# A change to a kernel

A Trainium2 kernel in Tile. Each change is traced through the code before it is run; then its result is given, and at the end why.

## The inputs

From the reference program:

~~~python
D_MODEL = 1024
BATCH = 1
SEQ = 1024
DEPTH = 2
DEC_BATCH = 1
DEC_SEQ = 64
PAST_LEN = 512
CHUNK = 64
PLE_DIM = 256
EPS = 1e-6
NEG_INF = -1e30
Q_BLOCK = 128
MLA_HEADS = 8
MLA_NOPE = 64
MLA_ROPE = 32
MLA_V = 64
MLA_Q_RANK = 256
MLA_KV_RANK = 128
MLA_WIDTH = MLA_HEADS * MLA_V
ROPE_THETA = 10000.0
POOL_WINDOWS = (2, 4, 8, 16)
POOL_GROUP_DIM = 64
POOL_WIDTH = 4 * POOL_GROUP_DIM
POOL_HIST = 15
CA_HEADS = 4
CA_HEAD_DIM = 64
CA_WIDTH = CA_HEADS * CA_HEAD_DIM
CA_LEFT_CHUNKS = 8
CA_WINDOW = CA_LEFT_CHUNKS * CHUNK
CA_MAX_REL = 128
N_BRANCH = 3
IN_SIZES = (MLA_Q_RANK, MLA_KV_RANK + MLA_ROPE, MLA_WIDTH, POOL_WIDTH, POOL_WIDTH, 3 * CA_WIDTH, CA_WIDTH, N_BRANCH * D_MODEL)
IN_TOTAL = MLA_Q_RANK + MLA_KV_RANK + MLA_ROPE + MLA_WIDTH + 2 * POOL_WIDTH + 4 * CA_WIDTH + N_BRANCH * D_MODEL
kernel_name = "hybrid_stream_mla_pool_chunkattn_step"
~~~

The reference program's inputs, by name, type and shape:

~~~text
x_prompt: float32 [1, 1024, 1024]
x_sample: float32 [1, 64, 1024]
cache_mla_ckv: float32 [2, 1, 512, 128]
cache_mla_krope: float32 [2, 1, 512, 32]
cache_ca_k: float32 [2, 1, 512, 4, 64]
cache_ca_v: float32 [2, 1, 512, 4, 64]
state_pool: float32 [2, 1, 15, 256]
p_prompt: float32 [2, 1, 1024, 256]
p_sample: float32 [2, 1, 64, 256]
norm_in: float32 [2, 1024]
w_in: float32 [2, 1024, 5536]
mla_q_norm: float32 [2, 256]
mla_w_uq: float32 [2, 256, 768]
mla_kv_norm: float32 [2, 128]
mla_w_ukv: float32 [2, 128, 1024]
mla_qn_nope: float32 [2, 64]
mla_qn_rope: float32 [2, 32]
mla_kn_nope: float32 [2, 64]
mla_kn_rope: float32 [2, 32]
w_o_mla: float32 [2, 512, 1024]
pool_w: float32 [2, 4, 64, 64]
pool_scale: float32 [2, 256]
w_o_pool: float32 [2, 256, 1024]
ca_qn: float32 [2, 64]
ca_kn: float32 [2, 64]
ca_rel_bias: float32 [2, 4, 257]
w_o_ca: float32 [2, 256, 1024]
w_out: float32 [2, 1024, 1024]
ple_norm: float32 [2, 1024]
w_ple_gate: float32 [2, 1024, 1024]
w_ple_proj: float32 [2, 256, 1024]
~~~

## The kernel

This version passes the check below. Parts that the changes do not touch are left out, as marked.

~~~python
from contextlib import ExitStack
import numpy as np
import concourse.bacc as bacc
import concourse.bass as bass
import concourse.tile as tile
from concourse import mybir
from concourse.bass_utils import run_bass_kernel_spmd
F32 = mybir.dt.float32
F32R = mybir.dt.float32r
BF16 = mybir.dt.bfloat16
AF = mybir.ActivationFunctionType
ALU = mybir.AluOpType
AX = mybir.AxisListType
PSUM = bass.MemoryType.PSUM
DRAM = bass.MemoryType.DRAM
L = 2
T = 1088
H = T // 2
C = H // 2
KT = 1600
EPS = 1e-6
NEG = -1e30
Z_HQ, Z_CKV, Z_KR, Z_QC, Z_KC, Z_VC, Z_UB = 0, 2, 3, 4, 6, 8, 10
Z_GA, Z_GB, Z_GC, Z_MIX = 12, 16, 18, 20
NZ = 44
W_ORDER = (0, 4, 1, 5, 2, 6, 3, 7, 8, 9) + tuple(range(10, 22))
# ... lines 27 to 32 stand in the diff
    def __init__(self, src, out, begin=None, mid=None):
        self.src, self.out, self.begin, self.mid = src, out, begin, mid
class K:
    def __init__(self, nc, tc, d):
        self.nc, self.tc, self.d = nc, tc, d
        self.tasks = []
    @staticmethod
    def raw(ap):
        return ap.bitcast(F32) if ap.dtype == F32R else ap
# ... lines 42 to 48 stand in the diff
                return
            try:
# ... lines 51 to 56 stand in the diff
    def hi(self, out, src, e="a"):
        nc = self.nc
        if e == "a":
            nc.scalar.copy(out, src)
        elif e == "v":
            nc.vector.tensor_copy(out, src)
        else:
            nc.gpsimd.tensor_scalar(out, src, 1.0, 1.0, op0=ALU.mult, op1=ALU.mult)
    def lo(self, out, src, hi, e="v"):
        (self.nc.vector if e == "v" else self.nc.gpsimd).tensor_sub(out, src, hi)
    def split(self, src, hi, lo, eh="a", el="v"):
        self.hi(hi, src, eh)
        self.lo(lo, src, hi, el)
    def mm3(self, ps, wh, wl, xh, xl, first=True, last=True):
        mm = self.nc.tensor.matmul
        mm(ps, lhsT=wh, rhs=xh, start=first, stop=False)
        mm(ps, lhsT=wh, rhs=xl, start=False, stop=False)
        mm(ps, lhsT=wl, rhs=xh, start=False, stop=last)
    def pool(self, name, side="left", bufs=1, **kw):
        return self.tc.tile_pool(name=name, bufs=bufs, side=side, reuse_waits="tile", **kw)
    def setup(self, es):
        tc, nc, d = self.tc, self.nc, self.d
        c = es.enter_context(tc.tile_pool(name="const", bufs=1))
        dp = es.enter_context(tc.tile_pool(name="scratch", bufs=1, space=DRAM))
        self.pg = es.enter_context(tc.tile_pool(name="pg", bufs=2, space=PSUM))
        self.pn = es.enter_context(tc.tile_pool(name="pn", bufs=2, space=PSUM))
        self.po = es.enter_context(tc.tile_pool(name="po", bufs=2, space=PSUM))
        self.sw = c.tile([128, NS], F32, name="sw")
        self.ld(self.sw, d["sw"])
        self.gn, self.gh = [], []
        for l in range(L):
            g = c.tile([128, NG], F32, name=f"gn{l}")
            self.ld(g, d["gains"][l])
            gh = c.tile([128, NG], F32, name=f"gh{l}")
            nc.vector.tensor_scalar(gh, g, -0.5, None, op0=ALU.mult)
            nc.vector.tensor_scalar(gh[:, G_CQ:G_CQ + 1], g[:, G_CQ:G_CQ + 1], -0.0625, None, op0=ALU.mult)
            self.gn.append(g)
            self.gh.append(gh)
# ... lines 95 to 98 left out
        self.cp = es.enter_context(tc.tile_pool(name="chain", bufs=3))
# ... lines 100 to 115 left out
        self.cq_d = f("cq", [2, 2, 128, T], F32R)
        self.ck_d = f("ck", [2, 128, KT], F32R)
        self.kr_d = f("kr", [2, 32, KT], F32R)
        self.q_d = f("q", [8, 2, 96, T], F32R)
        self.k_d = f("k", [4, 2, 128, KT], F32R)
        self.qc_d = f("qc", [2, 2, 128, T], F32R)
        self.kc_d = f("kc", [2, 2, 128, KT], F32R)
        self.vc_d = f("vc", [128, 13, 4, 128], F32R)
# ... lines 124 to 128 left out
    def rstd(self, sqs, col, ng, dst, w=T):
        nc = self.nc
        nb = (w + 127) // 128
        n = nb * ng
        ps = self.pn.tile([128, 512], F32, tag="n", name="ms")
        for b in range(nb):
            c0 = min(b * 128, w - 128)
            for i, sq in enumerate(sqs):
                nc.tensor.matmul(ps[:, b * ng:(b + 1) * ng], lhsT=sq[:, c0:c0 + 128], rhs=self.sw[:, col:col + ng],
                                 start=i == 0, stop=i == len(sqs) - 1)
        yield
        ch = self.cp.tile([128, 3, 32], F32, tag="chain", name="chain")
        r0, a, r = (ch[:, i, :n] for i in range(3))
        nc.scalar.activation(r0, ps[:, :n], AF.Abs_reciprocal_sqrt, bias=self.eps)
        nc.vector.tensor_mul(a, r0, r0)
        nc.vector.scalar_tensor_tensor(a, ps[:, :n], EPS, a, op0=ALU.add, op1=ALU.mult)
        nc.vector.scalar_tensor_tensor(r, a, 3.0, r0, op0=ALU.subtract, op1=ALU.mult)
        yield
        pt = self.pn.tile([128, 512], F32, tag="n", name="rT")
        nc.tensor.transpose(pt[:n, :128], r, self.ident)
        rt = self.cp.tile([32, 128], F32, tag="rt", name="rt")
        nc.vector.tensor_copy(rt[:n], pt[:n, :128])
        rd = self.dp.tile([ng, w], F32, name=f"rd{self.nr}")
        self.nr += 1
        m = nb - 1
        self.ld(rd[:, :m * 128].rearrange("g (b c) -> b g c", c=128), rt[:m * ng])
        self.ld(rd[:, m * 128:], rt[m * ng:n, m * 128 - (w - 128):])
        for g in range(ng):
            p = 128 // ng
            self.ld(dst[g * p:(g + 1) * p], rd[g:g + 1].to_broadcast([p, w]))
        yield
    def bop_tiles(self, pool):
        self.bop = {n: tuple(pool.tile([128, 4, H], F32R, name=f"{n}{s}") for s in "hl") for n in BOPS}
    def operand(self, n, f, kbs, eh, el):
        nc = self.nc
        for i, kb in enumerate(kbs):
            b11, b12, b21, b22 = f[kb]
            src = {"B11": b11, "T1": b12, "T2": b22, "B21": b21, "B22": b22, "T3": b11, "T4": b21}[n]
# ... lines 167 to 172 left out
            h, lo = self.bop[n]
            self.split(src, h[:, kb], lo[:, kb], eh[i % len(eh)], el[i % len(el)])
# ... lines 175 to 186 left out
    def quarters(a, b):
        return a[:, :H], a[:, H:], b[:, :H], b[:, H:]
    def gemm_pools(self, es):
        self.wp = es.enter_context(self.pool("wp", self.G))
    def gemm(self, pairs):
        nc, wp = self.nc, self.wp
        raw, wop, tmp = {}, {}, {}
        N = len(pairs)
        LA = 2
        def load(p, kh):
            if p < N:
                r = wp.tile([128, 4, 256], F32, tag="wraw", name="wraw", bufs=self.nraw)
                self.ld(r, pairs[p].src(kh))
                raw[p, kh] = r
        def prep(i):
# ... lines 202 to 204 left out
            a11, a21 = raw[p, 0][:, :, :128], raw[p, 0][:, :, 128:]
            a12, a22 = raw[p, 1][:, :, :128], raw[p, 1][:, :, 128:]
# ... lines 207 to 211 left out
            if n == "S2":
                t("S1", "S1", a21, a22, nc.vector.tensor_add)
                src = t("S2", "S2", tmp["S1"], a11, nc.vector.tensor_sub)
            elif n == "S3":
                src = t("S3", "S3", a11, a21, nc.vector.tensor_sub)
            elif n == "S4":
                src = t("S4", "S3", a12, tmp["S2"], nc.vector.tensor_sub)
            elif n == "S1":
                src = tmp["S1"]
            else:
                src = {"A11": a11, "A12": a12, "A22": a22}[n]
            hl = wp.tile([128, 2, 4, 128], F32R, tag="wop", name="wop", bufs=3)
            self.split(src, hl[:, 0], hl[:, 1], "a", "g" if j in (2, 4, 5) else "v")
# ... lines 225 to 233 left out
        for p, pair in enumerate(pairs):
# ... lines 235 to 238 left out
            for j in range(7):
                hl = wop.pop(p * 7 + j)
                bh, bl = self.bop[BOPS[j]]
                ps = self.pg.tile([128, 2, 512], F32, tag="g", name="g")
# ... lines 243 to 275 left out
    def half(t, ti):
        return t[:, ti * H:(ti + 1) * H].rearrange("p (a c) -> p a c", a=2)
# ... lines 278 to 325 left out
    def w_pairs(self, l, begin):
        nc, d = self.nc, self.d
        gh, zd = self.gh[l], self.z_d[l]
# ... lines 329 to 337 left out
            return S["sp"].tile([128, T], dt, tag=tag, name=name)
        def store_hl(t, dsts, rows=slice(0, 128)):
            h, lo = tmp("hi", "zh", F32R), tmp("lo", "zl", F32R)
# ... lines 341 to 344 left out
        def norm(tiles, col, ng, gcol, dst):
            sqs = []
            for i, t in enumerate(tiles):
                sq = tmp("sq" if i == 0 else "r", "sq")
# ... lines 349 to 372 left out
        ptok, stok = slice(0, 1024), slice(1024, T)
        def keydst(dt, rows=slice(0, 128)):
            return [(dt[0][rows, :1024], dt[1][rows, :1024], ptok), (dt[0][rows, 1536:], dt[1][rows, 1536:], stok)]
        def values(j, t):
            for b0, nb in ((0, 4), (4, 4), (12, 1)):
                ps = self.pn.tile([128, 4, 128], F32, tag="n", name="vt")
                for b in range(nb):
                    c0 = 960 if b0 == 12 else (b0 + b) * 128
                    nc.tensor.transpose(ps[:, b], t[:, c0:c0 + 128], self.ident)
                yield
                h = tmp("hi", "vh", F32R)[:, :1024].rearrange("p (b h c) -> p b h c", b=4, h=2)
                p0 = 64 if b0 == 12 else 0
                if p0:
                    nc.gpsimd.memset(h[:64, :nb].bitcast(F32), 0.0)
                src = ps[p0:, :nb].rearrange("p b (h c) -> p b h c", h=2)
                self.split(src, h[p0:, :nb, :, :64], h[p0:, :nb, :, 64:])
                self.st(self.vc_d[l][:, b0:b0 + nb, 2 * j:2 * j + 2], h[:, :nb])
                yield
        def caches():
            for j in range(2):
                t = tmp("sq", "kcache")
                self.ld(t[:, :512], d["cak_c"][l, j])
                yield
                h, lo = tmp("hi", "zh", F32R), tmp("lo", "zl", F32R)
                self.split(t[:, :512], h[:, :512], lo[:, :512], "a", "g")
                self.st(self.kc_d[l][j, 0][:, 1024:1536], h[:, :512])
                self.st(self.kc_d[l][j, 1][:, 1024:1536], lo[:, :512])
                yield
            t = tmp("sq", "ckvcache")
# ... lines 402 to 404 left out
            h, lo = tmp("hi", "zh", F32R), tmp("lo", "zl", F32R)
            self.split(t[:, :512], h[:, :512], lo[:, :512], "a", "g")
            self.split(t[64:96, 512:1024], h[64:96, 512:1024], lo[64:96, 512:1024], "a", "g")
            for i, x in enumerate((h, lo)):
# ... lines 409 to 411 left out
            t = tmp("sq", "vcache")[:, :1024].rearrange("p (b h c) -> p b h c", b=4, h=4)
            self.ld(t, d["cav_c"][l])
            yield
            for i in range(2):
                h = tmp("hi", "vh", F32R)[:, :1024].rearrange("p (b h c) -> p b h c", b=2, h=4)
                self.split(t[:, 2 * i:2 * i + 2], h[..., :64], h[..., 64:], "a", "g")
                self.st(self.vc_d[l][:, 8 + 2 * i:10 + 2 * i], h)
                yield
        def done(k):
            a, b = z.pop(k), z.pop(k + 1)
            if k == Z_HQ:
                def dst(i, t):
                    store_hl(t, [(self.cq_d[l][0, i], self.cq_d[l][1, i], slice(0, T))])
                self.tasks.append(norm([a, b], S_256, 1, G_Q, dst))
            elif k == Z_CKV:
# ... lines 427 to 429 left out
                def dst2(i, t):
                    self.st(d["krope"][l], t[64:96])
                    store_hl(t, keydst(self.kr_d[l], slice(0, 32)), slice(64, 96))
                self.tasks.append(norm([a], S_128, 1, G_KV, dst1))
                self.tasks.append(norm([b], S_QH, 2, G_KR, dst2))
            elif k in (Z_QC, Z_KC):
                for j, t in enumerate((a, b)):
                    def dst(_, t, j=j):
# ... lines 438 to 440 left out
                        else:
                            store_hl(t, [(self.qc_d[l][j, 0], self.qc_d[l][j, 1], slice(0, T))])
                    self.tasks.append(norm([t], S_64, 2, G_CQ if k == Z_QC else G_CK, dst))
            else:
                for j, t in enumerate((a, b)):
                    if k == Z_VC:
                        self.st(d["cav"][l][j], t)
                        self.tasks.append(values(j, t))
                    else:
                        self.st(zd[k + j], t)
        def out(k, mi, ti, op, ps, sb):
            m = k + mi
            if m not in z:
                z[m] = S["sp"].tile([128, T], F32, tag="z", name="z", bufs=4)
            o = self.half(z[m], ti)
            nc.vector.tensor_tensor(o, sb, ps, op=op)
            nc.gpsimd.tensor_mul(o, o, self.half(self.r, ti))
# ... lines 458 to 463 left out
            if (mi, ti) == (0, 1):
                done(k)
        def pair(i, p):
            return Pair(lambda kh: d["win"][l, p, kh], lambda *a: out(2 * p, *a), start if i == 0 else None,
                        lambda j: self.fill(2))
        return [pair(i, p) for i, p in enumerate(W_ORDER)], lambda: S["es"].close()
    def finish(self, xo, x, m, ti, l, gcol):
        c = slice(ti * H, ti * H + H)
        self.st(xo[m][:, c], x[m][:, c])
        self.sumsq(x[m], (m, ti) in ((0, 0), (4, 1)), ti)
        self.late.append(lambda e="g": self.gain(x[m][:, c], l, gcol, m, e))
    def gains(self, j):
        while len(self.late) > (2 if j < 6 else 3):
# ... lines 477 to 480 left out
    def out_pairs(self, l):
# ... lines 482 to 489 left out
        def out(p, mi, ti, op, ps, sb):
            o = self.half(x[p + 4 * mi], ti)
# ... lines 492 to 494 left out
            self.finish(self.xa_d[l], x, p + 4 * mi, ti, l, G_PLE)
# ... lines 496 to 501 left out
    def ple_pairs(self, l):
# ... lines 503 to 506 left out
        def new(src):
            t = self.xp.tile([128, T], F32, tag="x", name="x", bufs=8)
            self.ld(t, src)
# ... lines 510 to 516 left out
        def out(p, mi, ti, op, ps, sb):
# ... lines 518 to 520 left out
            nc.vector.tensor_mul(t, t, self.half(self.r, ti))
            nc.scalar.activation(t, t, AF.Sigmoid)
            g, o = self.half(pp[m], ti), self.half(x[m], ti)
            nc.vector.tensor_mul(g, g, t)
            nc.gpsimd.tensor_add(o, o, g)
            if last:
                self.st(xo[m][:, ti * H:(ti + 1) * H], x[m][:, ti * H:(ti + 1) * H])
            else:
                self.finish(xo, x, m, ti, l + 1, G_IN)
# ... lines 530 to 549 left out
        return [Pair(lambda kh, p=p: d["wpg"][l, p, kh], lambda *a, p=p: out(p, *a), lambda p=p: begin(p),
                     mid if p == 3 else None) for p in range(4)], next_begin
    def attention(self, units, look=2):
        pv = []
        n = len(units)
        for i in range(n + look + 1):
            t = units[i - look] if look <= i < n + look else None
# ... lines 557 to 563 stand in the diff
                t.transposes(0)
            if i < n:
                units[i].exp()
            if t:
                t.transposes(4)
# ... lines 569 to 597 stand in the diff
        def norm():
            nc.vector.reciprocal(st[:, 3:4], st[:, 2:3])
            nc.gpsimd.tensor_scalar(u.p[:, :n], u.p[:, :n], st[:, 3:4], 1.0, op0=ALU.mult, op1=ALU.mult)
        u.norm = norm
    def unit(self, u, blocks, n, grp, qb, v, o, r0):
# ... lines 603 to 608 stand in the diff
            if samp:
                u.end()
        u.weigh = weigh
    def transp(self, p, bb, cols, grp, samp, half):
        if not bb:
            return
        nc = self.nc
        w = 64 if samp else 128
        o = 0 if samp else 128 * half
        ps = self.pn.tile([128, 4, 128], F32, tag="n", name="pT")
        for j, c0 in enumerate(cols):
            nc.tensor.transpose(ps[:, j], p[:, c0:c0 + 128], self.ident)
        for b in bb:
            if b // 4 not in grp:
                grp[b // 4] = self.sp.tile([128, 4, 2, 256], F32R, tag="PT", name="PT", bufs=4)
            grp.setdefault("have", {}).setdefault(b, set()).add(half)
        j = 0
        while j < len(bb):
            m = min(len(bb) - j, 4 - bb[j] % 4)
            t = grp[bb[j] // 4][:, bb[j] % 4:bb[j] % 4 + m]
            self.split(ps[:, j:j + m, 128 - w:], t[:, :, 0, o:o + w], t[:, :, 1, o:o + w], "a", "v")
            j += m
    def weigh(self, grp, v, o, r0, c0, w):
        nc = self.nc
        have = grp["have"]
        if w == 256:
            for b, hs in have.items():
                if len(hs) == 1:
                    z = 128 * (1 - next(iter(hs)))
                    nc.gpsimd.memset(grp[b // 4][:, b % 4, :, z:z + 128].bitcast(F32), 0.0)
        ps = self.po.tile([128, 512], F32, tag="o", name="pv")
        bl = sorted(have)
        for i, b in enumerate(bl):
            t = grp[b // 4]
# ... lines 643 to 647 left out
        nc.vector.tensor_add(o[r0:r0 + 64, c0:c0 + w], ps[:64, :w], t[:64, :w])
    def gated(self, l, o, gate, i):
        g = self.sp.tile([128, T], F32, tag="gate", name="gate", bufs=1)
# ... lines 651 to 654 left out
    def ca_units(self, l):
        nc, d, sp = self.nc, self.d, self.sp
        hd, ot, vt = {}, {}, {}
        def load(h):
            if h > 3:
                return self.mla_load(0)
            r, j = slice(64 * (h % 2), 64 * (h % 2) + 64), h // 2
# ... lines 662 to 679 stand in the diff
            u = Unit()
            samp = qb == 8
            blocks = list(range(8, 13)) if samp else list(range(max(0, qb - 4), qb + 1))
            n = 576 if samp else 128 * len(blocks)
            nb = 2 if n > 512 else 1
            w = n // nb
            k0 = 1024 if samp else 128 * blocks[0]
            q0 = 960 if samp else 128 * qb
            def o():
                if h // 2 not in ot:
                    ot[h // 2] = sp.tile([128, T], F32, tag="o", name="o", bufs=2)
                return ot[h // 2]
            def end():
                if h % 2:
# ... lines 694 to 712 stand in the diff
                                               op0=ALU.add, scale=1.0, scalar=-3e38, op1=ALU.max, accum_out=st[:, 0:1])
                self.softmax(u, s[:, :n], n, 0, st, 1.0)
            u.scores = scores
            return u
        units = []
        for h in range(4):
            grp = None
            for qb in range(9):
                if qb % 2 == 0:
                    grp = {}
                units.append(unit(h, qb, grp))
        return units
    def mla_load(self, h):
        if h > 7:
            return
        l, sp = self.l, self.sp
        while self.ready["k"] <= h // 2 or self.ready["q"] <= h:
            self.fill()
        j, i = h // 2, h % 2
        t = []
        for n, (a, tag) in enumerate(((T, "Q0"), (T, "Q1"), (KT, "K0"), (KT, "K1"))):
            x = sp.tile([128, a], F32R, tag=tag, name=tag)
            if n < 2:
                self.ld(x[0:96], self.q_d[l][h, n])
            else:
# ... lines 738 to 767 stand in the diff
        scale = float(np.float32(96.0) ** np.float32(-0.5))
        self.l = l
        ot = {}
        class Unit:
            pass
        def unit(h, qb, grp):
            u = Unit()
            samp = qb == 8
            blocks = list(range(8, 13)) if samp else list(range(qb + 1))
            n = 576 if samp else 128 * len(blocks)
            nb = 2 if n > 512 else 1
            w = n // nb
            k0 = 1024 if samp else 0
            q0 = 960 if samp else 128 * qb
            def o():
                if h // 2 not in ot:
                    ot[h // 2] = sp.tile([128, T], F32, tag="o", name="o", bufs=2)
                return ot[h // 2]
            def end():
                if h % 2:
                    j = h // 2
# ... lines 789 to 800 stand in the diff
                for i, (q, k) in enumerate(((qh, kh), (qh, kl), (ql, kh))):
                    for c in range(nb):
                        nc.tensor.matmul(ps[:, c, :ww], lhsT=q[0:96, q0:q0 + 128], rhs=k[0:96, k0 + c * w:k0 + c * w + ww],
                                         start=i == 0, stop=i == 2 and (samp or c < nb - 1))
                if not samp:
                    nc.tensor.matmul(ps[:, nb - 1, w - 64:w], lhsT=self.mq, rhs=self.mk, start=False, stop=True)
                st = sp.tile([128, 4], F32, tag="st", name="st", bufs=4)
                pv = ps[:, :nb, :w]
                nc.vector.tensor_reduce(st[:, 0:1], pv, axis=AX.XY, op=ALU.max)
                self.softmax(u, pv, n, nb, st, scale)
            u.scores = scores
            return u
        units = []
        for h in range(8):
            grp = None
            for qb in range(9):
                if qb % 2 == 0:
                    grp = {}
                units.append(unit(h, qb, grp))
# ... lines 820 to 825 stand in the diff
            s2 = es.enter_context(self.pool("s2e", self.B, 2))
            yield from self.ple_proj(l, s2)
        while self.ready["o"] < 2:
            yield
        with ExitStack() as es:
            s2 = es.enter_context(self.pool("s2b", self.B, 2))
            yield from self.merge_bc(l, s2)
    def keys(self, l, sp):
# ... lines 834 to 840 stand in the diff
            self.ld(ck[i], self.ck_d[l][i])
        yield
        pend = []
        def apply(j, t, r):
            nc.vector.tensor_mul(t, t, r)
            for c in (slice(0, 800), slice(800, KT)):
                h = sp.tile([128, 800], F32R, tag="h", name="kh", bufs=2)
                lo = sp.tile([128, 800], F32R, tag="h", name="kl", bufs=2)
                self.split(t[:, c], h, lo, "a", "g")
                self.ld(self.k_d[l][j, 0][:, c], h)
                self.ld(self.k_d[l][j, 1][:, c], lo)
                yield
# ... lines 853 to 869 stand in the diff
            yield from self.rstd([sq], S_64, 2, r, KT)
            pend = [apply(j, t, r)]
        for f in pend:
            yield from f
    def queries(self, l, sp):
        nc, d = self.nc, self.d
        cq = [sp.tile([128, 2, T], F32R, tag=f"cq{i}", name="cq", bufs=1) for i in range(2)]
        for i in range(2):
            for j in range(2):
                self.ld(cq[i][:, j], self.cq_d[l][i, j])
        gcs = sp.tile([128, T], F32, tag="gcs", name="gcs", bufs=1)
        self.ld(gcs, d["cs"])
        nc.vector.tensor_scalar(gcs, gcs, self.gh[l][:, G_QH:G_QH + 1], None, op0=ALU.mult)
        yield
        pend = []
        def apply(h, t, r):
            nc.gpsimd.tensor_mul(t, t, r)
            rot = sp.tile([128, T], F32, tag="sq", name="rot", bufs=2)
# ... lines 888 to 898 stand in the diff
            yield
        for h in range(8):
            wr = sp.tile([128, 2, 128], F32, tag="wr", name="wr")
# ... lines 902 to 922 stand in the diff
    def pool_branch(self, l, sp):
        nc, d = self.nc, self.d
        zd = self.z_d[l]
        W = 1120
        for j in range(2):
            u = sp.tile([128, W], F32, tag="pu", name="pu")
# ... lines 929 to 935 left out
            g = sp.tile([128, T], F32, tag="pg", name="pgate")
# ... lines 937 to 940 left out
            def dbl(dst, src, s, p0=0):
                nc.gpsimd.tensor_add(dst[p0:, s:], src[p0:, s:], src[p0:, :W - s])
                nc.scalar.copy(dst[p0:, :s], src[p0:, :s])
# ... lines 944 to 958 left out
            nc.vector.scalar_tensor_tensor(pl[:, :1024], b[:, 16:1040], sc, u[:, 16:1040], op0=ALU.mult, op1=ALU.subtract)
            nc.vector.scalar_tensor_tensor(pl[:, 1024:], b[:, 1056:], sc, u[:, 1056:], op0=ALU.mult, op1=ALU.subtract)
# ... lines 961 to 963 left out
            hi = sp.tile([128, T], F32R, tag="ph", name="ph")
            lo = sp.tile([128, T], F32R, tag="plo", name="plo")
            self.split(pl, hi, lo, "a", "g")
            wr = sp.tile([128, 128], F32, tag="pw", name="pw")
            self.ld(wr, d["poolw"][l, j])
            wh = sp.tile([128, 2, 128], F32R, tag="pwh", name="pwh")
            self.split(wr, wh[:, 0], wh[:, 1])
            yield
            yield
            o = sp.tile([128, T], F32, tag="po", name="po")
            for c0, c1 in CH3:
                ps = self.po.tile([128, 512], F32, tag="o", name="pbm")
                self.mm3(ps[:, :c1 - c0], wh[:, 0], wh[:, 1], hi[:, c0:c1], lo[:, c0:c1])
                nc.vector.scalar_tensor_tensor(o[:, c0:c1], ps[:, :c1 - c0], self.gn[l][:, G_PS + j:G_PS + j + 1],
                                               g[:, c0:c1], op0=ALU.mult, op1=ALU.mult)
                yield
            self.ld(self.mbo_d[l][j], o)
    def merge_bc(self, l, sp):
        nc, d = self.nc, self.d
        zd = self.z_d[l]
        for ti in range(2):
            tc_ = slice(ti * H, ti * H + H)
            hl = []
            for j in range(4):
                t = sp.tile([128, H], F32, tag="of", name="of")
                self.ld(t, (self.mbo_d[l][j] if j < 2 else self.o_d[l][j - 2])[:, tc_])
                h = sp.tile([128, H], F32R, tag=f"oh{j}", name="oh", bufs=1)
                lo = sp.tile([128, H], F32R, tag=f"ol{j}", name="ol", bufs=1)
                self.split(t, h, lo, "a", "g")
                hl.append((h, lo))
                yield
            for m in range(8):
                wr = sp.tile([128, 4, 128], F32, tag="wr", name="wr")
                self.ld(wr, d["wbc"][l, m])
                g1 = sp.tile([128, H], F32, tag="g1", name="g1")
                self.ld(g1, zd[Z_MIX + 8 + m][:, tc_])
                g2 = sp.tile([128, H], F32, tag="g2", name="g2")
                self.ld(g2, zd[Z_MIX + 16 + m][:, tc_])
                w = sp.tile([128, 2, 4, 128], F32R, tag="w", name="w")
                self.split(wr, w[:, 0], w[:, 1])
                yield
                for g, b in ((g1, 0), (g2, 2)):
                    for c in range(2):
                        cc = slice(c * C, c * C + C)
                        ps = self.po.tile([128, 512], F32, tag="o", name="mps")
                        for k in (b, b + 1):
                            self.mm3(ps[:, :C], w[:, 0, k], w[:, 1, k], hl[k][0][:, cc], hl[k][1][:, cc], k == b, k == b + 1)
                        nc.vector.tensor_mul(g[:, cc], g[:, cc], ps[:, :C])
# ... lines 1012 to 1014 left out
    def ple_proj(self, l, sp):
        nc, d = self.nc, self.d
        for ti in range(2):
            tc_ = slice(ti * H, ti * H + H)
            hl = []
            for j in range(2):
                t = sp.tile([128, H], F32, tag="of", name="pf")
                self.ld(t, d["p"][l, j][:, tc_])
                h = sp.tile([128, H], F32R, tag=f"oh{j}", name="ph", bufs=1)
                lo = sp.tile([128, H], F32R, tag=f"ol{j}", name="pl", bufs=1)
                self.split(t, h, lo, "a", "g")
                hl.append((h, lo))
                yield
            for m in range(8):
                wr = sp.tile([128, 2, 128], F32, tag="wr", name="wr")
                self.ld(wr, d["wpp"][l, m])
                w = sp.tile([128, 2, 2, 128], F32R, tag="w", name="w")
                self.split(wr, w[:, 0], w[:, 1])
                o = sp.tile([128, H], F32, tag="g1", name="o")
                yield
                for c in range(2):
                    cc = slice(c * C, c * C + C)
                    ps = self.po.tile([128, 512], F32, tag="o", name="pps")
                    for k in range(2):
                        self.mm3(ps[:, :C], w[:, 0, k], w[:, 1, k], hl[k][0][:, cc], hl[k][1][:, cc], k == 0, k == 1)
                    nc.scalar.copy(o[:, cc], ps[:, :C])
                yield
                self.ld(self.pp_d[l][m][:, tc_], o)
    def last_pair(self, l):
        self.mg = ExitStack()
        self.mg.enter_context(self.pool("pad", self.B)).tile([128, 1024], F32, name="pad")
        op = self.mg.enter_context(self.pool("ohl", self.B))
        hl = []
        for j in range(4):
            h = op.tile([128, T], F32R, name=f"oh{j}")
            lo = op.tile([128, T], F32R, name=f"ol{j}")
            if j < 3:
                t = self.sp.tile([128, T], F32, tag="of", name="of", bufs=1)
# ... lines 1053 to 1055 left out
            self.split(t, h, lo, "a", "v")
            hl.append((h, lo))
        return hl
    def merge(self, l, hl):
        nc, d = self.nc, self.d
        zd = self.z_d[l]
        sp = self.mg.enter_context(self.pool("mg", self.B, 2))
        f = {}
        tl = {}
        def load(m):
            wr = sp.tile([128, 4, 128], F32, tag="wr", name="wr")
            self.ld(wr, d["woa"][l, m])
# ... lines 1068 to 1072 left out
            self.split(wr, w[:, 0], w[:, 1])
# ... lines 1074 to 1076 left out
        for i, m in enumerate(order):
# ... lines 1078 to 1080 left out
            for ti in range(2):
                ps = self.pg.tile([128, 2, 512], F32, tag="g", name="mps")
                for k in range(4):
                    for c in range(2):
                        cc = slice(ti * H + c * C, ti * H + (c + 1) * C)
                        self.mm3(ps[:, c, :C], w[:, 0, k], w[:, 1, k], hl[k][0][:, cc], hl[k][1][:, cc], k == 0, k == 3)
                nc.vector.tensor_tensor(self.half(g, ti), self.half(g, ti), ps[:, :, :C], op=ALU.mult)
                nc.gpsimd.tensor_add(self.half(mb, ti), self.half(mb, ti), self.half(g, ti))
# ... lines 1089 to 1092 left out
def program(nc, tc, d):
    with ExitStack() as es:
        k = K(nc, tc, d)
        k.setup(es)
        k.late = []
        k.nraw = 2
        bes, ges = ExitStack(), ExitStack()
        def pools():
            k.gemm_pools(ges)
            k.xes = ExitStack()
            k.xp = k.xes.enter_context(k.pool("x", k.G))
        k.B, k.O, k.G = "left", "right", "right"
        k.bop_tiles(bes.enter_context(k.pool("bop", k.B)))
        pools()
        pairs, close = k.w_pairs(0, k.start)
        k.gemm(pairs)
        k.drain()
        for l in range(L):
# ... lines 1111 to 1117 stand in the diff
            k.G = k.B
            k.B, k.O = k.O, k.B
            pools()
            pairs = k.out_pairs(l)
            ple, nb = k.ple_pairs(l)
            pairs += ple
            if l < L - 1:
                w, close = k.w_pairs(l + 1, nb)
# ... lines 1126 to 1133 left out
def pack(i):
# ... lines 1135 to 1151 left out
    qr = f["mla_qn_rope"]
    g[:, :, G_QH] = np.concatenate([f["mla_qn_nope"], qr, rot32(qr)], 1)
    g[:, :, G_KN] = np.concatenate([f["mla_kn_nope"]] * 2, 1)
# ... lines 1155 to 1163 left out
    sw[:64, S_64] = sw[64:, S_64 + 1] = sw[:64, S_QH] = 1.0 / 64
    sw[64:96, S_QH + 1] = 1.0 / 32
# ... lines 1166 to 1208 left out
    bs = np.zeros((L, 4, 128, 576), np.float32)
    bs[:, :, 64:] = rb[:, :, np.clip(kk - qq, -128, 128) + 128]
    o["bias_s"] = bs
# ... lines 1212 to 1214 left out
def unpack(r):
# ... lines 1216 to 1219 left out
    ckv, kr, ck, cv = tok(r["ckv"]), tok(r["krope"]), tok(r["cak"]), tok(r["cav"])
    pool = lambda a: ca(a.reshape(L, 256, 15).transpose(0, 2, 1)[:, None])
    return (ca(y[None, :1024]), ca(y[None, 1024:]),
            ca(ckv[:, :, :1024]), ca(kr[:, :, :1024]), ca(hd(ck[:, :, 512:1024])), ca(hd(cv[:, :, 512:1024])), pool(r["poolp"]),
            ca(ckv[:, :, 1024:]), ca(kr[:, :, 1024:]), ca(hd(ck[:, :, 1024:])), ca(hd(cv[:, :, 1024:])), pool(r["pools"]))
# ... lines 1225 to 1234 left out
~~~

## The check

Each version is built for the chip and then run in the instruction-level simulator with its race detector on. The run must end, and the outputs must be finite and agree with the reference within bounds. A version can fail by a data race, a semaphore race, a deadlock, NaN or inf, wrong values, a read of memory that it has not written, or a refusal by the build. The simulator fills memory that was never written with NaN and refuses most reads of bytes that still belong to an earlier tile. Tile gives a tile its slot at its first write; tiles of one tag take their slots in the order in which the code first writes them, while other ready work may be reordered; a deadlock over slots is found when the kernel is built.

## Change 1, to the kernel above

~~~diff
--- before.py
+++ after.py
@@ -27,6 +27,7 @@
 G_IN, G_PLE, G_Q, G_KV, G_KR, G_QH, G_KN, G_CQ, G_CK, G_PS, NG = 0, 8, 16, 18, 19, 20, 21, 22, 23, 24, 26
 S_1024, S_256, S_128, S_64, S_QH, NS = 0, 1, 2, 3, 5, 7
 CH3 = ((0, 364), (364, 728), (728, T))
+RATE_CA, RATE_MLA = 0.3, 0.17
 PROD = ("A11", "S2", "A12", "S3", "S1", "A22", "S4")
 BOPS = ("B11", "T2", "B21", "T3", "T1", "T4", "B22")
 class Pair:
@@ -42,7 +43,7 @@
     def ld(self, out, in_):
         self.nc.sync.dma_start(out=self.raw(out), in_=self.raw(in_))
     def st(self, out, in_):
-        self.nc.gpsimd.dma_start(out=self.raw(out), in_=self.raw(in_))
+        self.nc.sync.dma_start(out=self.raw(out), in_=self.raw(in_))
     def fill(self, n=1):
         for _ in range(n):
             if not self.tasks:
@@ -51,6 +52,11 @@
                 next(self.tasks[0])
             except StopIteration:
                 self.tasks.pop(0)
+    def pace(self, x):
+        self.due += x * self.rate
+        n = int(self.due)
+        self.due -= n
+        self.fill(n)
     def drain(self):
         while self.tasks:
             self.fill()
@@ -557,7 +563,7 @@
             todo, pv = pv, []
             if i < n:
                 units[i].scores()
-                self.fill(self.nfill)
+                self.pace(units[i].work)
             for f in todo:
                 f()
             if t:
@@ -569,29 +575,23 @@
             if i < n:
                 units[i].norm()
             if t:
-                self.fill(self.nfill)
+                self.pace(t.work)
             if t and t.last:
                 pv.append(t.weigh)
     def attn_phase(self, l):
         with ExitStack() as es:
             self.heads = {}
             self.ready = {"k": 0, "q": 0, "o": 0}
-            with self.pool("s2k", self.B, 2) as sk, self.pool("s2q", self.B, 2) as sq:
-                a = [self.keys(l, sk), self.queries(l, sq)]
-                while a:
-                    for g in list(a):
-                        try:
-                            next(g)
-                        except StopIteration:
-                            a.remove(g)
             self.sp = es.enter_context(self.pool("at", self.O, 2))
             self.tasks.append(self.stream2(l))
+            self.due, self.rate = 0, RATE_CA
             self.attention(self.ca_units(l) + self.mla_units(l))
             self.drain()
             return self.last_pair(l)
     def softmax(self, u, s, n, nb, st, scale):
         nc = self.nc
-        u.p = self.sp.tile([128, 1024], F32, tag="P", name="P", bufs=3)
+        if not hasattr(u, "p"):
+            u.p = self.sp.tile([128, 1024], F32, tag="P", name="P", bufs=3)
         v = u.p[:, :n].rearrange("p (a c) -> p a c", a=nb) if nb else u.p[:, :n]
         nc.vector.tensor_scalar(st[:, 1:2], st[:, 0:1], -scale, None, op0=ALU.mult)
         u.exp = lambda: nc.scalar.activation(v, s, AF.Exp, bias=st[:, 1:2], scale=scale, accum_out=st[:, 2:3])
@@ -603,6 +603,7 @@
         samp = qb == 8
         cols = [min(128 * i, n - 128) for i in range(len(blocks))]
         u.last = samp or qb % 2 == 1
+        u.work = len(blocks)
         u.transposes = lambda i: self.transp(u.p, blocks[i:i + 4], cols[i:i + 4], grp, samp, qb % 2)
         def weigh():
             self.weigh(grp, v, o(), r0, 1024 if samp else 256 * (qb // 2), 64 if samp else 256)
@@ -662,18 +663,21 @@
             q = sp.tile([128, T], F32R, tag="Q0", name="Q")
             k1 = sp.tile([128, KT], F32R, tag="K0", name="K1")
             k2 = sp.tile([128, KT], F32R, tag="K1", name="K2")
-            bp = sp.tile([128, 640], F32, tag="bp", name="bp", bufs=1)
-            bs = sp.tile([128, 576], F32, tag="bs", name="bs", bufs=1)
+            bp = sp.tile([128, 640], F32, tag="bp", name="bp")
+            bs = sp.tile([128, 576], F32, tag="bs", name="bs")
             for i, (qr, kk) in enumerate(((slice(0, 64), k1), (slice(64, 128), k2))):
                 self.ld(q[qr], self.qc_d[l][j, i][r])
                 self.ld(kk[0:64], self.kc_d[l][j, i][r])
                 self.ld(kk[64:128], self.kc_d[l][j, i][r])
             self.ld(bp, d["bias_p"][l, h])
             self.ld(bs, d["bias_s"][l, h])
-            if h % 2 == 0:
-                vt[j] = sp.tile([128, 13, 2, 128], F32R, tag="V", name="V", bufs=2)
-                self.ld(vt[j], self.vc_d[l][:, :, h:h + 2])
             hd[h] = (q, k1, k2, bp, bs)
+        def load_v(h):
+            if h > 3:
+                self.vt = {0: self.values(l, 0)}
+                return
+            vt[h] = sp.tile([128, 13, 128], F32R, tag="V", name="V")
+            self.ld(vt[h], self.vc_d[l][:, :, h])
         class Unit:
             pass
         def unit(h, qb, grp):
@@ -694,19 +698,22 @@
                     self.gated(l, ot[h // 2], self.z_d[l][Z_GC + h // 2], h // 2)
                     self.ready["o"] += 1
             u.end = end
-            self.unit(u, blocks, n, grp, qb, lambda b: vt[h // 2][:, b, h % 2], o, 64 * (h % 2))
+            self.unit(u, blocks, n, grp, qb, lambda b: vt[h][:, b], o, 64 * (h % 2))
             def scores():
                 if qb == 0:
                     if h == 0:
                         load(0)
+                        load_v(0)
                     load(h + 1)
+                if qb == 4:
+                    load_v(h + 1)
                 q, k1, k2, bp, bs = hd[h]
                 ps = self.pg.tile([128, 2, 512], F32, tag="g", name="S")
                 for kk in (k1, k2):
                     for c in range(nb):
                         nc.tensor.matmul(ps[:, c, :w], lhsT=q[:, q0:q0 + 128], rhs=kk[:, k0 + c * w:k0 + (c + 1) * w],
                                          start=kk is k1, stop=kk is k2)
-                s = sp.tile([128, 640], F32, tag="s", name="s")
+                s = u.p = sp.tile([128, 1024], F32, tag="P", name="P", bufs=3)
                 st = sp.tile([128, 4], F32, tag="st", name="st", bufs=4)
                 v3 = lambda t: t.rearrange("p (a c) -> p a c", a=nb)
                 nc.vector.tensor_tensor_reduce(out=v3(s[:, :n]), in0=ps[:, :nb, :w], in1=v3(bs if samp else bp[:, 640 - n:]),
@@ -738,30 +745,27 @@
                 self.ld(x[0:64], self.k_d[l][j, n - 2][64 * i:64 * i + 64])
                 self.ld(x[64:96], self.kr_d[l][n - 2])
             t.append(x)
-        if i == 0:
-            self.vt = getattr(self, "vt", {})
-            self.vt[j] = self.values(l, j)
         self.heads[h] = t
-    def values(self, l, j):
+    def values(self, l, h):
         nc, sp = self.nc, self.sp
-        if j == 0:
+        if h == 0:
             self.ckf = sp.tile([128, KT], F32, tag="ckf", name="ckf", bufs=1)
             self.ld(self.ckf[:, :1024], self.d["ckv"][l][:, :1024])
             self.ld(self.ckf[:, 1024:1536], self.d["ckv_c"][l])
             self.ld(self.ckf[:, 1536:], self.d["ckv"][l][:, 1024:])
             self.wv = sp.tile([128, 512], F32, tag="wv", name="wv", bufs=1)
             self.ld(self.wv, self.d["wukv"][l][:, 512:])
-        v = sp.tile([128, 13, 2, 128], F32R, tag="V", name="V", bufs=2)
+        v = sp.tile([128, 13, 128], F32R, tag="V", name="V")
         nc.gpsimd.memset(v[0:64, 12].bitcast(F32), 0.0)
-        for b0, nb in ((0, 4), (4, 4), (8, 4), (12, 1)):
-            ps = self.po.tile([128, 4, 128], F32, tag="o", name="vps")
+        for b0, nb in ((0, 8), (8, 5)):
+            ps = self.po.tile([128, 8, 64], F32, tag="o", name="vps")
             for b in range(nb):
                 c0 = min((b0 + b) * 128, KT - 128)
-                nc.tensor.matmul(ps[:, b], lhsT=self.ckf[:, c0:c0 + 128], rhs=self.wv[:, j * 128:(j + 1) * 128],
+                nc.tensor.matmul(ps[:, b], lhsT=self.ckf[:, c0:c0 + 128], rhs=self.wv[:, h * 64:(h + 1) * 64],
                                  start=True, stop=True)
-            p0 = 64 if b0 == 12 else 0
-            src = ps[p0:, :nb].rearrange("p b (h c) -> p b h c", h=2)
-            self.split(src, v[p0:, b0:b0 + nb, :, :64], v[p0:, b0:b0 + nb, :, 64:])
+            for b1, b2, p0 in ((b0, min(b0 + nb, 12), 0), (12, b0 + nb, 64)):
+                if b1 < b2:
+                    self.split(ps[p0:, b1 - b0:b2 - b0], v[p0:, b1:b2, :64], v[p0:, b1:b2, 64:])
         return v
     def mla_units(self, l):
         nc, d, sp = self.nc, self.d, self.sp
@@ -789,12 +793,14 @@
                     self.gated(l, ot[j], self.z_d[l][Z_GA + j], 2 + j if j < 3 else None)
                     self.oa3 = ot[j]
             u.end = end
-            self.unit(u, blocks, n, grp, qb, lambda b: self.vt[h // 2][:, b, h % 2], o, 64 * (h % 2))
+            self.unit(u, blocks, n, grp, qb, lambda b: self.vt[h][:, b], o, 64 * (h % 2))
             def scores():
-                if qb == 0:
-                    self.nfill = 1
+                if h == 0 and qb == 0:
+                    self.rate = RATE_MLA
                 if qb == 1:
                     self.mla_load(h + 1)
+                if qb == 4 and h < 7:
+                    self.vt[h + 1] = self.values(l, h + 1)
                 qh, ql, kh, kl = self.heads[h]
                 ps = self.pg.tile([128, 2, 512], F32, tag="g", name="S")
                 ww = max(w, 256)
@@ -820,6 +826,10 @@
         return units
     def stream2(self, l):
         with ExitStack() as es:
+            yield from self.keys(l, es.enter_context(self.pool("s2k", self.B, 2)))
+        with ExitStack() as es:
+            yield from self.queries(l, es.enter_context(self.pool("s2q", self.B, 2)))
+        with ExitStack() as es:
             s2 = es.enter_context(self.pool("s2p", self.B, 1))
             yield from self.pool_branch(l, s2)
         with ExitStack() as es:
@@ -834,7 +844,7 @@
         nc, d = self.nc, self.d
         ck = [sp.tile([128, KT], F32R, tag=f"ck{i}", name="ck", bufs=1) for i in range(2)]
         w = sp.tile([128, 2, 512], F32R, tag="w", name="w", bufs=1)
-        wr = sp.tile([128, 512], F32, tag="wr", name="wr", bufs=1)
+        wr = sp.tile([128, 800], F32, tag="h", name="wr", bufs=2)[:, :512]
         self.ld(wr, d["wukv"][l][:, :512])
         self.split(wr, w[:, 0], w[:, 1], "a", "g")
         for i in range(2):
@@ -853,17 +863,16 @@
             self.ready["k"] += 1
         for j in range(4):
             t = sp.tile([128, KT], F32, tag="t", name="kt", bufs=2)
-            sq = sp.tile([128, KT], F32, tag="sq", name="ksq", bufs=2)
+            sq = sp.tile([128, KT], F32, tag="sq", name="ksq", bufs=1)
             m = slice(j * 128, j * 128 + 128)
-            for c0 in (0, 800):
-                ps = self.pg.tile([128, 2, 512], F32, tag="g", name="kps")
-                for c in range(2):
-                    cc = slice(c0 + 400 * c, c0 + 400 * c + 400)
-                    self.mm3(ps[:, c, :400], w[:, 0, m], w[:, 1, m], ck[0][:, cc], ck[1][:, cc])
-                v2 = lambda x: x[:, c0:c0 + 800].rearrange("p (a c) -> p a c", a=2)
-                nc.scalar.activation(v2(sq), ps[:, :, :400], AF.Square)
-                nc.vector.tensor_scalar(v2(t), ps[:, :, :400], self.gh[l][:, G_KN:G_KN + 1], None, op0=ALU.mult)
-                yield
+            for c0 in range(0, KT, 400):
+                ps = self.po.tile([128, 512], F32, tag="o", name="kps")
+                cc = slice(c0, c0 + 400)
+                self.mm3(ps[:, :400], w[:, 0, m], w[:, 1, m], ck[0][:, cc], ck[1][:, cc])
+                nc.scalar.activation(sq[:, cc], ps[:, :400], AF.Square)
+                nc.vector.tensor_scalar(t[:, cc], ps[:, :400], self.gh[l][:, G_KN:G_KN + 1], None, op0=ALU.mult)
+                if c0 == 400 or c0 == 1200:
+                    yield
             for f in pend:
                 yield from f
             r = sp.tile([128, KT], F32, tag="r", name="kr", bufs=2)
@@ -888,11 +897,11 @@
             nc.scalar.copy(rot[64:96], t[96:128])
             yield
             nc.vector.tensor_add(t[64:96], t[64:96], rot[64:96])
-            hi = sp.tile([128, T], F32R, tag="h", name="qh", bufs=3)
+            hi = sp.tile([128, T], F32R, tag="h", name="qh", bufs=2)
             self.hi(hi[:96], t[:96], "a")
             self.ld(self.q_d[l][h, 0], hi[:96])
             yield
-            lo = sp.tile([128, T], F32R, tag="h", name="ql", bufs=3)
+            lo = sp.tile([128, T], F32R, tag="h", name="ql", bufs=2)
             nc.vector.tensor_sub(lo[:96], t[:96], hi[:96])
             self.ld(self.q_d[l][h, 1], lo[:96])
             self.ready["q"] += 1
@@ -902,21 +911,20 @@
             self.ld(wr, d["wuq"][l, h])
             w = sp.tile([128, 2, 2, 128], F32R, tag="w", name="w")
             self.split(wr, w[:, 0], w[:, 1])
-            t = sp.tile([128, T], F32, tag="t", name="qt", bufs=3)
+            t = sp.tile([128, T], F32, tag="t", name="qt", bufs=2)
             sq = sp.tile([128, T], F32, tag="sq", name="qsq", bufs=2)
-            for ti in range(2):
-                ps = self.pg.tile([128, 2, 512], F32, tag="g", name="qps")
-                for c in range(2):
-                    cc = slice(ti * H + c * C, ti * H + c * C + C)
-                    for k in range(2):
-                        self.mm3(ps[:, c, :C], w[:, 0, k], w[:, 1, k], cq[0][:, k, cc], cq[1][:, k, cc], k == 0, k == 1)
-                nc.scalar.activation(self.half(sq, ti), ps[:, :, :C], AF.Square)
-                nc.vector.tensor_mul(self.half(t, ti), ps[:, :, :C], self.half(gcs, ti))
-                yield
-            r = sp.tile([128, T], F32, tag="r", name="qr", bufs=2)
-            yield from self.rstd([sq], S_QH, 2, r)
+            for c0, c1 in CH3:
+                ps = self.po.tile([128, 512], F32, tag="o", name="qps")
+                cc, n = slice(c0, c1), c1 - c0
+                for k in range(2):
+                    self.mm3(ps[:, :n], w[:, 0, k], w[:, 1, k], cq[0][:, k, cc], cq[1][:, k, cc], k == 0, k == 1)
+                nc.scalar.activation(sq[:, cc], ps[:, :n], AF.Square)
+                nc.vector.tensor_mul(t[:, cc], ps[:, :n], gcs[:, cc])
+                yield
             for f in pend:
                 yield from f
+            r = sp.tile([128, T], F32, tag="r", name="qr", bufs=1)
+            yield from self.rstd([sq], S_QH, 2, r)
             pend = [apply(h, t, r)]
         for f in pend:
             yield from f
@@ -1111,7 +1119,6 @@
             close()
             ges.close()
             bes.close()
-            k.nfill = 2
             hl = k.attn_phase(l)
             k.bop_tiles(bes.enter_context(k.pool("bop", k.O)))
             k.merge(l, hl)
~~~

### Trace

1. Inventory, in diff order.
- `RATE_CA, RATE_MLA`: two host floats.
- `st` moves from the gpsimd queue to the sync queue.
- `pace` is new and uses `self.due` and `self.rate`. `attention` calls it with `.work`.
- `attn_phase` drops the up-front run of `keys` and `queries`. They move into `stream2`, in pools "s2k" then "s2q" on side `self.B`, beside "at" on `self.O`.
- `softmax` allocates "P" only if `u.p` is absent. CA `scores` writes its biased scores into a "P" tile and tag "s" goes.
- `bp`, `bs` go from 1 buffer to 2. V goes from `[128,13,2,128]` per head pair to `[128,13,128]` per head, with new load places.
- MLA `values` goes per head, with PSUM tile `[128,8,64]`.
- `keys` and `queries` move from "pg" to "po", with fewer buffers. `wr` joins tag "h", and `rstd` moves after `pend` in `queries`.
- `k.nfill` is removed.

2. Names. Is each new name set before it is read? `self.due, self.rate = 0, RATE_CA` stands before `self.attention(...)`. `u.work = len(blocks)` is set in `K.unit`, which both unit builders call before `scores` can run. `self.l` is set when `mla_units(l)` is evaluated, before `attention` starts. Every printed use of `nfill` is replaced.

3. `st` on SP. Is each store legal in hardware descriptor generation? The DMA page of the Trainium skill ties cast and accumulate to GpSimd. `raw` bitcasts F32R to F32 on both sides, and the printed stores are F32 or F32R with no accumulate. None transposes. The page also says that two DMAs of one queue are not ordered, so a read-back such as `ck_d` or `q_d` needs a completion wait. `ck_d`, `q_d` and `vc_d` are made by the scratch helper, and Tile generates such waits from its record of accesses. `d["ckv"]` is written in the gemm phase and read in `values` at CA head 3; it goes through the same access record. The descriptor limit of 65,535 per engine is far off: the `vc_d` store has at most 128·4·2 runs.

4. Can the tasks fail to reach what attention waits for? `load(4)` at CA h=3, qb=0 calls `mla_load(0)`, which fills while `ready["k"] <= 0` or `ready["q"] <= 0`. `stream2` now runs all of `keys` (k reaches 4), then `queries` (q reaches 8). The `while self.ready["o"] < 2: yield` loop comes later, so an `mla_load` spin never depends on it. For h=7 the condition is q <= 7, and q ends at 8. That loop is met after CA heads 1 and 3 have raised "o" to 2. No generator calls `fill` on itself. If the paces give too few steps, `mla_load` and `drain` supply the rest: CA gives 2·140·0.3 = 84 steps, MLA about 2·328·0.17 = 111.

5. "P" with 3 buffers, now written in `scores`. At trip i=0, P0 is written; at i=1, P1. At i=2, P2 is written in `scores`, then unit 0 is transposed. At i=3, P3 needs P0, whose last transposes were coded in trip 2. A middle trip i=20 needs P17, transposed at 19. At i=36 the first MLA unit writes P in `exp` and needs P33, transposed at 35. Three live tiles fit. The exponential now runs in place: `v = u.p[:, :n]` with `s[:, :n]`, an identical pattern, elementwise on ScalarE. `norm` follows. For n=640 or 576 the written columns cover `cols`, whose last is n-128.

6. V slots, two per tag. CA: V0 comes at trip 0, V1 at trip 4, V2 at trip 13. Head 0's last unit is 8; its `weigh` enters `pv` at trip 10 and runs at trip 11. So V0 is free before trip 13. V3 comes at 22 and needs V1, last weighed at trip 20. MLA V0 comes at trip 31 through `load_v(4)`, needing V2, last used at 29. The following ones keep the nine-trip spacing, and `h < 7` stops the last. CA units read the local `vt[h]`; MLA units read `self.vt[h]`, created as `{0: ...}` and extended at qb=4 of the head before. Nothing replaces the dict while MLA heads need it.

7. Are V's contents right? `self.vc_d[l][:, :, h]` from `[128,13,4,128]` gives `[128,13,128]`, and the writer's index `2*j:2*j+2` makes dimension 2 the head. In `values`, the first pass has b0=0, nb=8: the range (0,8,0) copies `ps[:,0:8]`, and (12,8) is skipped. The second has b0=8, nb=5: (8,12,0) copies `ps[:,0:4]`; (12,13,64) copies `ps[64:,4:5]`. Block 12 uses c0 = min(1536,1472) = 1472, so rows 64 to 127 are tokens 1536 to 1599. Rows 0 to 63 are zeroed by the memset. The weight slice `h*64` matches the old `j*128` plus the half. The PSUM tile is 8·64·4 = 2048 bytes, one bank. Several `start=True` matmuls share it, yet each is a complete group; the PSUM page says such a start clears bits, not data, so earlier columns survive.

8. Q, K, `bp` and `bs` slots. `load(2)` at trip 9 takes head 0's slots, and head 0's last scores were at trip 8. `mla_load(1)` at MLA qb=1 takes the slots of CA head 3, whose scores are finished. All reads precede the new first writes.

9. `keys`. Four pieces of 400 columns cover 1600, each 1600 bytes in one bank and consumed by ScalarE and VectorE before the yield. `sq` with one buffer is read in the first segment of `rstd`, before the next j writes it. `wr` is the first 512 columns of an 800-wide "h" tile and only those are read; it is released after the split, before `kh` and `kl` cycle. "t" and "r" hold j and j-1, two each.

10. `queries`. Could moving `rstd` strand a slot? The sequence of tag "sq" is qsq0, qsq1, rot0, qsq2, rot1. rot0 needs qsq0, read by head 0's `rstd`; qsq2 needs the slot of rot0, read in `apply(0)`, or of qsq1, read by head 1's `rstd` after `pend`. `r` with one buffer: r1 is first written after `apply(0)` multiplied by r0. "t": t2 needs t0, finished in `apply(0)`. "h": hi and lo are live together, exactly two. `CH3` covers 0 to 1088 with at most 364 columns, so `sq`, `t` and `gcs` are complete.

11. PSUM across yields. `ms` stays in one "n" slot over a yield while attention writes pT tiles. Each pT is copied out in its own call, and the reader of `ms` depends on none of them, so no cycle forms. No "po" tile lives over a yield in the new code. The pools total 4+2+2 banks, unchanged.

12. Space. "at", printed tags without the small "st": Q 17,408; K 25,600; bp and bs 9,728; V 13,312; P 12,288; PT 32,768; o 8,704; gate 4,352; ckf and wv 8,448; of 4,352; together 136,960. "s2q": 17,408+4,352+2,048+4,096+8,704·3+4,352 = 58,368; "s2k" is 55,296. The sum is 195,328 of about 212,992, leaving some 17 KB for constants, chain and the unseen weigh temporary. The constants are partly left out, so the total cannot be formed fully. Opposite sides keep pool nesting in order, and each stream pool closes before the next opens.

13. Weighing. No race, slot cycle, unwritten read or wrong index appears. The riskiest new access is the per-head V tile reused at qb=4; `if qb == 4` against the last `weigh` at offset 2 of that head closes it. What remains is SBUF space with partly unseen constants. The forecast is a pass.

Verdict before the run: it passes the check (chance of passing: 84 in 100).

### Result

The version passed the check.

## Why change 1 passed

A near version deadlocked:

~~~text
DeadlockException: Deadlock detected!
Tile V_7109 (needed by I-7110, InstMemset from kernel.py::755) is waiting for a slot of tag 'V' (without tag= or offset=, a tile's tag is its name) of pool 'at' (bufs=2); all of that tag's slots are held by V_6196, V_6675.
Tile gate_8526 (needed by I-8527, InstDMACopy from kernel.py::44) is waiting for a slot of tag 'gate' (without tag= or offset=, a tile's tag is its name) of pool 'at' (bufs=1); all of that tag's slots are held by gate_7707.
[cut]
~~~

From that version to this one:

~~~diff
--- before.py
+++ after.py
@@ -672,7 +672,11 @@
             self.ld(bp, d["bias_p"][l, h])
             self.ld(bs, d["bias_s"][l, h])
+            hd[h] = (q, k1, k2, bp, bs)
+        def load_v(h):
+            if h > 3:
+                self.vt = {0: self.values(l, 0)}
+                return
             vt[h] = sp.tile([128, 13, 128], F32R, tag="V", name="V")
             self.ld(vt[h], self.vc_d[l][:, :, h])
-            hd[h] = (q, k1, k2, bp, bs)
         class Unit:
             pass
@@ -700,5 +704,8 @@
                     if h == 0:
                         load(0)
+                        load_v(0)
                     load(h + 1)
+                if qb == 4:
+                    load_v(h + 1)
                 q, k1, k2, bp, bs = hd[h]
                 ps = self.pg.tile([128, 2, 512], F32, tag="g", name="S")
@@ -739,11 +746,8 @@
                 self.ld(x[64:96], self.kr_d[l][n - 2])
             t.append(x)
-        v = self.values(l, h)
-        self.vt[h] = v
         self.heads[h] = t
     def values(self, l, h):
         nc, sp = self.nc, self.sp
         if h == 0:
-            self.vt = {}
             self.ckf = sp.tile([128, KT], F32, tag="ckf", name="ckf", bufs=1)
             self.ld(self.ckf[:, :1024], self.d["ckv"][l][:, :1024])
@@ -796,4 +800,6 @@
                 if qb == 1:
                     self.mla_load(h + 1)
+                if qb == 4 and h < 7:
+                    self.vt[h + 1] = self.values(l, h + 1)
                 qh, ql, kh, kl = self.heads[h]
                 ps = self.pg.tile([128, 2, 512], F32, tag="g", name="S")
~~~

The tightest place is tag "V", which has two slots. Tile gives slots in written order, so the tile two heads on waits for the last `weigh` of the head whose slot it takes, and it must be first written after that `weigh` where the `weigh` depends on work behind the write.

With `look=2` and `pv` deferred one trip, the last unit of head h-1 (unit 9h-1) is weighed in trip 9h+2. `if qb == 4` puts the next first write in trip 9h+4: V2 in trip 13 against 11, V3 in 22 against 20, and the first MLA V in 31 against 29.

The near version wrote V inside `load(h + 1)` in trip 9h, or inside `mla_load(h + 1)` through `v = self.values(l, h)` in trip 9h+1. Both come before the 9h+2 `weigh` that frees the slot.

The message shows this: V_7109, needed by an `InstMemset`, the one in `values`, waits while V_6196 and V_6675 hold both slots. The code shows a likely way for the cycle to close: `values` takes both slots of PSUM tag "o" for its two `vps` tiles, their copies into V need the V slot, and the `weigh` that would free V needs an "o" slot for `pv`, which is written later. The "gate" wait is then probably a consequence. The message names neither the heads nor the rest of the cycle. The rule is Tile's slot order, from the message and the code.

The trace in hindsight. The forecast was right. Step 6 decided it: it ran the V writes against the deferred `weigh` with the right trips (13 against 11, 22 against 20, 31 against 29).

The 84 and about 111 fill steps, the 136,960, 58,368 and 55,296 byte sums and the eight PSUM banks all recount.

Step 12 could not form the full total because the constants and the `weigh` temporary are left out; the passing build settles that doubt. Step 3 leaned on Tile's access record for DRAM read-backs, with the `ck_d` stores unseen; the simulator pass reports no race for them and proves nothing about the chip.

To carry over. When a tile with two slots changes from one per head pair to one per head in a software-pipelined loop, compute the trip of its new first write and the trip of the deferred last reader of the tile two back. The write must be coded after that reader where the reader depends on work behind the write, such as the "o" slots that `values` takes here.
